# A change to a kernel

A Trainium2 kernel in raw Bass. Each change is traced through the code before it is run; then its result is given, and at the end why.

## The inputs

From the reference program:

~~~python
D_MODEL = 1024
BATCH = 1
SEQ = 256
DEPTH = 2
DEC_BATCH = 8
DEC_SEQ = 16
PAST_LEN = 128
CHUNK = 64
H_A = 4
DH_A = 64
H_B = 4
DK_B = 64
DV_B = 128
GATE_RANK = 16
GATE_TAU = 16.0
GLA_BLOCK = 64
H_C = 4
DH_C = 64
H_IDX = 4
D_IDX = 64
TOPK_MAX = 256
D_FF = 2816
SB_BLOCK = 128
DSA_BLOCK = 64
MACARON_W = 0.5
EPS = 1e-6
MIX_WIDTH = H_A * DH_A + H_B * DV_B + H_C * DH_C
IN_COLS = (H_A * DH_A, H_A * DH_A, H_A * DH_A,
           H_B * DK_B, H_B * DK_B, H_B * DV_B, H_B * DV_B, GATE_RANK,
           H_C * DH_C, DH_C, DH_C, H_IDX * D_IDX, D_IDX, H_IDX)
D_IN = sum(IN_COLS)
SPLIT_POINTS = tuple(int(v) for v in np.cumsum(IN_COLS)[:-1])
kernel_name = 'hybrid_stream_encoder_step'
_drawn_inputs = setup_inputs
def setup_inputs(seed: int = 0) -> dict:
    key = jax.random.key(seed)
    ks = jax.random.split(key, 24)
    nrm = lambda k, shape, s: jax.random.normal(k, shape, jnp.float32) * s
    return {
        'x_prompt': nrm(ks[0], (BATCH, SEQ, D_MODEL), 1.0),
        'x_sample': nrm(ks[1], (DEC_BATCH, DEC_SEQ, D_MODEL), 1.0),
        'cache_k_sb': nrm(ks[2], (DEPTH, DEC_BATCH, PAST_LEN, H_A, DH_A), 1.0),
        'cache_v_sb': nrm(ks[3], (DEPTH, DEC_BATCH, PAST_LEN, H_A, DH_A), 1.0),
        'cache_k_dsa': nrm(ks[4], (DEPTH, DEC_BATCH, PAST_LEN, DH_C), 1.0),
        'cache_v_dsa': nrm(ks[5], (DEPTH, DEC_BATCH, PAST_LEN, DH_C), 1.0),
        'cache_k_idx': nrm(ks[6], (DEPTH, DEC_BATCH, PAST_LEN, D_IDX), 1.0),
        'state_gla': nrm(ks[7], (DEPTH, DEC_BATCH, H_B, DK_B, DV_B), 0.5),
        'c_prompt': nrm(ks[8], (BATCH, D_MODEL), 1.0),
        'c_sample': nrm(ks[9], (DEC_BATCH, D_MODEL), 1.0),
        'w_ada': nrm(ks[10], (DEPTH, D_MODEL, 9 * D_MODEL), 0.5 * D_MODEL ** -0.5),
        'b_ada': nrm(ks[11], (DEPTH, 9 * D_MODEL), 0.01),
        'norm_gains': 1.0 + nrm(ks[12], (DEPTH, 6, D_MODEL), 0.05),
        'w_ffn1_in': nrm(ks[13], (DEPTH, D_MODEL, 2 * D_FF), D_MODEL ** -0.5),
        'w_ffn1_out': nrm(ks[14], (DEPTH, D_FF, D_MODEL), D_FF ** -0.5),
        'w_ffn2_in': nrm(ks[15], (DEPTH, D_MODEL, 2 * D_FF), D_MODEL ** -0.5),
        'w_ffn2_out': nrm(ks[16], (DEPTH, D_FF, D_MODEL), D_FF ** -0.5),
        'w_in': nrm(ks[17], (DEPTH, D_MODEL, D_IN), D_MODEL ** -0.5),
        'w_gla_gate': nrm(ks[18], (DEPTH, GATE_RANK, H_B * DK_B), GATE_RANK ** -0.5),
        'b_gla_gate': nrm(ks[19], (DEPTH, H_B * DK_B), 0.1),
        'gla_norm': 1.0 + nrm(ks[20], (DEPTH, H_B * DV_B), 0.05),
        'w_out': nrm(ks[21], (DEPTH, MIX_WIDTH, D_MODEL), MIX_WIDTH ** -0.5),
    }
def setup_inputs(seed=0):
    import zlib
    import numpy as np
    out = dict(_drawn_inputs(seed))
    spreads = {}
    factors = {}
    for name, (base, spread) in spreads.items():
        noise = np.random.default_rng([zlib.crc32(name.encode()), seed]).standard_normal(out[name].shape)
        drawn = base * np.exp(spread * noise) if base else spread * noise
        out[name] = __import__('jax').numpy.asarray(drawn.astype(out[name].dtype))
    for name, factor in factors.items():
        out[name] = (out[name] * factor).astype(out[name].dtype)
    return out
~~~

## The kernel

This version passes the check below. Parts that the changes do not touch are left out, as marked.

~~~python
from contextlib import ExitStack
import concourse.bass as bass
from concourse import mybir
ALU = mybir.AluOpType
ACT = mybir.ActivationFunctionType
F32 = mybir.dt.float32
F32R = mybir.dt.float32r
AX = mybir.AxisListType.X
P = 128
EPS = 1e-6
MACARON_W = 0.5
GATE_TAU = 16.0
# ... lines 13 to 18 left out
        self.sem = ctx.enter_context(nc.semaphore(name))
        self.per_layer, self.step, self.start, self.before = per_layer, step, start, before
    def credit(self, engine):
        engine.sem_inc(self.sem, self.start)
    def at(self, layer, n):
        return layer * (self.per_layer * self.step) + (n * self.step + (self.start + self.before * self.step))
def encoder_program(nc, T):
    x_prompt, x_sample = T["x_prompt"], T["x_sample"]
    _, SEQ, D = x_prompt.shape
    B, S, _ = x_sample.shape
    DEPTH, _, PAST, HA, DH = T["cache_k_sb"].shape
    HB, DK, DV = T["state_gla"].shape[2:]
# ... lines 31 to 37 left out
    NP, NS = SEQ, B * S
    N = NP + NS
    TT = N // P
# ... lines 41 to 46 left out
    PAIRS = B // 2
# ... lines 48 to 51 left out
    QA, KA, VA, QB, KB, VB, RB, QC, QI, KV, KI = 0, 2, 4, 6, 8, 10, 14, 18, 20, 22, 23
    NU = 24
# ... lines 54 to 57 left out
    TM_KA, TM_VA, TM_VB, TM_KV, TM_KI = 0, 256, 512, 1024, 1152
    TM_W = 128 * len(TM_TILES)
    U_F1IN, U_F1OUT = 0, KF
    U_WIN = U_F1OUT + KF // 2
    U_WOUT = U_WIN + NU // 2
# ... lines 63 to 97 left out
    with ExitStack() as ctx:
# ... lines 99 to 126 left out
        ident = place("ident", [P, P])
        stat = place("stat", [P, 8 * TT])
        ones_v = place("ones_v", [P, P])
# ... lines 130 to 149 left out
        qa_bd = [t[:, 0:B * 32].rearrange("p (b r) -> p b r", r=32) for t in (rstd, sumsq)]
        snT = sq[:].rearrange("p a n -> p (a n)")[:, 0:PAIRS * P].rearrange("p (i r) -> p i r", r=P)
# ... lines 152 to 173 left out
        y = put("y", [P, KD, NP])
# ... lines 175 to 186 left out
        U = put("U", [P, NU, N])
        TM = put("TM", [P, TT, TM_W])
# ... lines 189 to 192 left out
        k_sb_raw = nc.alloc_sbuf_tensor_at("k_sb_raw", [P, B, 2 * P], F32, offset=stage_at)
        kc_raw = nc.alloc_sbuf_tensor_at("kc_raw", [P, B, 2, DH], F32, offset=stage_at + 8192)
        ki_raw = nc.alloc_sbuf_tensor_at("ki_raw", [P, B, 2, DH], F32, offset=stage_at + 12288)
        assert stage_end - stage_at == 16384
        put = overlay(phase)
        kcT = put("kcT", [P, B, P])
        kiT = put("kiT", [P, B, P])
        vc_past = put("vc_past", [P, B, 2, DH])
        qc_bd = put("qc_bd", [P, 2, B, 32])
        qi_bd = put("qi_bd", [P, 2, B, 32])
# ... lines 203 to 211 left out
        relu_s = put("relu_s", [P, PAIRS, NK])
        w_sel = scaled[:, 0:P]
        put = overlay(score_at[0])
        dsa_sw = put("dsa_sw", [P, PAIRS, NK])
        dsa_wT = nc.alloc_sbuf_tensor_at("dsa_wT", [P, HA, N], F32, offset=stage_at + 8192)
        dsa_swT = nc.alloc_sbuf_tensor_at("dsa_swT", [P, PAIRS, P], F32, offset=stage_at + 8192 + HA * N * 4)
        dsa_out = nc.alloc_sbuf_tensor_at("dsa_out", [P, 2, N], F32, offset=stage_at + 8192)
        k_rows = nc.alloc_sbuf_tensor_at("k_rows", [P, 4, 256], F32, offset=stage_at + 8192 + 2 * N * 4)
        gstate = nc.alloc_sbuf_tensor_at("gstate", [P, B, 2, DV], F32, offset=stage_at)
        put = overlay(phase)
        kaT = put("kaT", [P, 2, B, P])
        va_past = put("va_past", [P, B, 2 * P])
        put("apart", [P, 2, B, 32])
        rest = put("rest", [P, HA, N + 2])
        rest_s = put("rest_s", [P, PAIRS, NK + 1])
        last_std = put("last_std", [P, N])
        put = overlay(phase)
        sb_wT = put("sb_wT", [P, HA, N])
        sb_swT = put("sb_swT", [P, PAIRS, P])
# ... lines 231 to 236 stand in the diff
        gla_out = put("gla_out", [P, HB, N])
        assert U_WOUT % 2 == 1
        att = nc.alloc_sbuf_tensor_at("att", [P, TT, HB * P], F32, offset=w_split_at[0])
        first_sqs = nc.alloc_sbuf_tensor_at("first_sqs", [P, 2, N], F32, offset=w_split_at[1])
        gla_sqs = [first_sqs[:, 0, :], first_sqs[:, 1, :], kc_dup[:], ki_dup[:]]
# ... lines 242 to 246 left out
        q_dec = U[:, QB:QB + 4, :].rearrange("p (c e) n -> p c e n", e=2)
# ... lines 248 to 250 left out
        ps = ctx.enter_context(nc.psum_tensor("ps", [P, 8, 512], F32))
        def sig(name, per_layer, step=1, start=0, before=0):
            return Signal(ctx, nc, name, per_layer, step, start, before)
        sem = lambda name: ctx.enter_context(nc.semaphore(name))
# ... lines 255 to 268 left out
        hi_ready = sig("hi_ready", UNITS)
        lo_ready = sig("lo_ready", UNITS, start=2)
        unit_used = sig("unit_used", UNITS, start=2)
# ... lines 272 to 317 left out
        v_cache_landed = [sig(f"v_cache_landed{i}", n, 16) for i, n in enumerate((2, 1))]
# ... lines 319 to 335 left out
        keep_ready = sig("keep_ready", 5)
        weights_ready = sig("weights_ready", 10)
        dsa_added = sig("dsa_added", 1)
        dsa_tr = sig("dsa_tr", HA + 1)
        dsa_act_copied = sig("dsa_act_copied", 1)
        dsa_dve_copied = sig("dsa_dve_copied", 1)
        new_copied = sig("new_copied", 1)
        dsa_out_copied = sig("dsa_out_copied", 2)
        dsa_hi = sig("dsa_hi", 1)
# ... lines 345 to 350 stand in the diff
        gate_mm = sig("gate_mm", 1, start=1)
        gate_split = sig("gate_split", 1)
        softplus_ready = sig("softplus_ready", 1)
        cum_ready = sig("cum_ready", 1)
        decay_ready = sig("decay_ready", 1)
        decay_exp = sig("decay_exp", 1)
# ... lines 357 to 366 left out
        gla_mm = sig("gla_mm", HB)
        gla_sq = sig("gla_sq", HB)
        gla_mean_mm = sig("gla_mean_mm", HB)
        gla_std = sig("gla_std", HB)
        gla_copied = sig("gla_copied", HB)
        gla_gated = sig("gla_gated", HB)
        gla_f32 = sig("gla_f32", HB)
        gla_hi = sig("gla_hi", HB)
        gla_lo = sig("gla_lo", HB)
# ... lines 376 to 379 left out
        def sample_view(rows, h, bank):
            return ps[rows, bank, :].rearrange("p (b c h t) -> p c h b t", c=2, h=2, t=S)[:, :, h, :, :]
        def gla_banks(h):
            c, e = h // 2, h % 2
            return ps[:, 4 + 2 * c, e * NP:(e + 1) * NP], ps[:, 5 + 2 * c, e * NS:(e + 1) * NS]
# ... lines 385 to 387 left out
        DSA_PV_BANK, SB_PV_BANK = 5, 2
        DSA_SAMPLE_BANK, SB_SAMPLE_BANK = 4, 1
# ... lines 390 to 394 left out
        def per_seq(component):
            return mod[:, component, :, 1:NSEQ].unsqueeze(3).broadcast_to([P, KD, B, S])
# ... lines 397 to 405 left out
        def prompt_chunk(f):
            return ps[:, PT_BANK[f // 2], (f % 2) * NP:(f % 2) * NP + NP]
# ... lines 408 to 502 left out
        def _(pool):
# ... lines 504 to 547 left out
            for l in range(DEPTH):
# ... lines 549 to 604 left out
                for half in range(2):
                    pool.dma_start(vc_past[:, :, half, :],
                                   T["cache_v_dsa"][l].rearrange("b p d -> p b d")).then_inc(v_cache_landed[0].sem, 16)
# ... lines 608 to 642 left out
                pool.wait_ge(pv_mm.sem, pv_mm.at(l, 3))
                pass_gate()
                pool.dma_start(va_past[:], T["cache_v_sb"][l].rearrange("b p h d -> p b (h d)")).then_inc(v_cache_landed[1].sem, 16)
                pool.wait_ge(tm_copied.sem, tm_copied.at(l, 6))
                pass_gate()
                for name, col, width in (("k_sb", TM_KA, 256), ("v_sb", TM_VA, 256), ("k_dsa", TM_KV, 64),
# ... lines 649 to 651 left out
                    pool.dma_start(dst, TM[:, 0:2, col:col + width]).then_inc(rows_stored.sem, 16)
                    dst = T[f"new_{name}_s"][l]
                    dst = dst.rearrange("b s h d -> (b s) (h d)") if width == 256 else dst.rearrange("b s d -> (b s) d")
                    pool.dma_start(dst, TM[:, 2, col:col + width]).then_inc(rows_stored.sem, 16)
# ... lines 656 to 660 left out
                for h in range(HB):
# ... lines 662 to 664 left out
                    pool.wait_ge(gla_copied.sem, gla_copied.at(l, h + 1))
# ... lines 666 to 673 left out
                pool.wait_ge(gla_gated.sem, gla_gated.at(l, HB))
                pool.wait_ge(gla_mm.sem, gla_mm.at(l, HB))
                pool.wait_ge(rows_stored.sem, rows_stored.at(l, 10))
                pool.wait_ge(states_stored.sem, states_stored.at(l, 4))
                pool.wait_ge(unit_used.sem, unit_used.at(l, U_WOUT + 2))
# ... lines 679 to 686 left out
        def _(act):
# ... lines 688 to 698 left out
            def ada(n, bank=ADA_BANK, rows=ada_rows):
                act.wait_ge(ada_used, n * 4 + 4)
                act.wait_ge(ada_tr, n)
                act.activation(rows[:], ps[:, bank, 0:256], ACT.Copy).then_inc(ada_rows_ready, 1)
            def ada_pair(n):
                act.wait_ge(ada_used, 4 * n + 8)
                act.wait_ge(ada_tr, n)
                act.activation(ada_rows[:], ps[:, ADA_BANK, 0:256], ACT.Copy).then_inc(ada_rows_ready, 1)
                act.activation(ada_rows_b[:], ps[:, ADA_BANK_B, 0:256], ACT.Copy).then_inc(ada_rows_ready, 1)
# ... lines 708 to 711 left out
            act.activation(first_hi[:], w_raw[0][:], ACT.Copy).then_inc(hi_ready.sem, 1)
# ... lines 713 to 715 left out
            act.activation(ada_rows[:, 0:P], ps[:, ADA_BANK, 0:P], ACT.Copy).then_inc(left_rows_ready, 1)
            for l in range(DEPTH):
                def split_hi(u, slot):
                    act.wait_ge(raw_landed[slot].sem, raw_landed[slot].at(l, 0) + (u // 2 + 1) * 32)
                    act.wait_ge(unit_used.sem, unit_used.at(l, 0) + (u - 1))
                    act.activation(w_hi[slot][:], w_raw[slot][:], ACT.Copy).then_inc(hi_ready.sem, 1)
                def split_first_hi(u, units_done):
                    act.wait_ge(raw_landed[u % 2].sem, raw_landed[u % 2].at(l, 0) + (u // 2 + 1) * 32)
                    act.wait_ge(unit_used.sem, unit_used.at(l, units_done))
                    act.activation(first_hi[:], w_raw[u % 2][:], ACT.Copy).then_inc(hi_ready.sem, 1)
                def split_hi_in_loop(j, u):
# ... lines 727 to 729 left out
                    act.activation(w_hi[slot][:], w_raw[slot][:], ACT.Copy).then_inc(hi_ready.sem, 1)
                def modulate(nth):
                    folded = ((FOLD_HEAD, FOLD_F2)[l], FOLD_F1[l], FOLD_GAP1[l])[nth]
                    act.wait_ge(gain_folded, folded)
                    for f in range(KD):
                        if nth == 0 and l == 0 and f == 0:
                            act.wait_ge(left_mod_ready, 1)
                        if nth == 0 and l == 0 and f == KD // 2:
                            act.wait_ge(ada_used, 8)
                            act.activation(ada_rows[:, P:2 * P], ps[:, ADA_BANK, 0:P], ACT.Copy).then_inc(ada_rows_ready, 1)
# ... lines 740 to 820 left out
                def w_in_unit(n, meanwhile=None):
# ... lines 822 to 825 left out
                    act.activation(U[:, WIN_TILES[n], :], ps[:, win_bank(n), 0:N], ACT.Copy).then_inc(u_even.sem, 1)
# ... lines 827 to 834 left out
                def copy_kvi():
                    act.wait_ge(kvi_tr.sem, kvi_tr.at(l, 1))
                    act.activation(TM[:, 0:2, TM_KV:TM_W], ps[:, 4, :].rearrange("p (t n) -> p t n", n=256), ACT.Copy)
                    act.activation(TM[:, 2, TM_KV:TM_W], ps[:, 5, 0:256], ACT.Copy).then_inc(kvi_ready.sem, 1)
                    for dst, tile in ((ki_dup, KI), (kc_dup, KV)):
                        for rows in (slice(0, 64), slice(64, 128)):
                            ins = act.activation(dst[rows, :], U[0:64, tile, :], ACT.Copy)
# ... lines 842 to 847 left out
                def copy_dsa_keys():
                    for g in range(4):
                        act.wait_ge(kt_tr.sem, kt_tr.at(l, g + 1))
                        act.activation((kcT, kiT)[g // 2][:, 4 * (g % 2):4 * (g % 2) + 4, :],
                                       ps[:, (6, 7, 4, 5)[g], :].rearrange("p (b k) -> p b k", k=P), ACT.Copy).then_inc(kt_ready.sem, 1)
# ... lines 853 to 856 left out
                def exponentials():
# ... lines 858 to 865 left out
                    for i in range(PAIRS):
# ... lines 867 to 869 left out
                def decays_and_dsa_weights():
# ... lines 871 to 875 left out
                    for h in range(2):
                        act.wait_ge(dsa_tr.sem, dsa_tr.at(l, h + 1))
                        act.activation(dsa_wT[:, h, :], ps[:, 4 + h, 0:N], ACT.Copy)
                    act.activation(dsa_swT[:, 0:2, :], ps[:, 4:6, N:N + P], ACT.Copy).then_inc(dsa_act_copied.sem, 1)
                def new_weights(bank, ready):
                    for i in range(PAIRS):
                        rows = slice(32 * i, 32 * i + 32)
                        ins = act.activation(snT[rows, i, :], ps[rows, bank, 0:P], ACT.Copy)
                    ins.then_inc(ready.sem, 1)
                def copy_new_and_values():
                    act.wait_ge(dsa_tr.sem, dsa_tr.at(l, HA + 1))
                    new_weights(7, new_copied)
                    act.wait_ge(pv_mm.sem, pv_mm.at(l, 2))
                    for c in range(2):
                        ins = act.activation(dsa_out[:, c, 0:NP], ps[:, DSA_PV_BANK + c, 0:NP], ACT.Copy)
# ... lines 891 to 893 left out
                def copy_sample_values_and_rows():
                    act.wait_ge(pv_mm.sem, pv_mm.at(l, 3))
                    for h in range(2):
                        rows = slice(64 * h, 64 * h + 64)
                        ins = act.activation(dsa_out[rows, :, NP:N].rearrange("p c (b t) -> p c b t", t=S),
                                             sample_view(rows, h, DSA_SAMPLE_BANK), ACT.Copy)
                    ins.then_inc(dsa_out_copied.sem, 1)
                    act.wait_ge(krow_tr.sem, krow_tr.at(l, 1))
                    act.activation(k_rows[:, 0:2, :], ps[:, 1, :].rearrange("p (t n) -> p t n", n=256), ACT.Copy)
# ... lines 903 to 905 left out
                def mix_prompts(c):
                    act.wait_ge(pv_mm.sem, pv_mm.at(l, 3 + c + 1))
                    act.activation(act_hi[:, c, 0:NP], ps[:, SB_PV_BANK + c, 0:NP], ACT.Copy).then_inc(mix_hi.sem, 1)
                def mix_samples():
                    act.wait_ge(pv_mm.sem, pv_mm.at(l, 6))
                    for h in range(2):
                        rows = slice(64 * h, 64 * h + 64)
                        ins = act.activation(act_hi[rows, 0:2, NP:N].rearrange("p c (b t) -> p c b t", t=S),
                                             sample_view(rows, h, SB_SAMPLE_BANK), ACT.Copy)
                    ins.then_inc(mix_hi.sem, 1)
                def copy_tm(n):
                    g, t = n // TT, n % TT
                    act.wait_ge(tm_tr.sem, tm_tr.at(l, n + 1))
                    act.activation(TM[:, t, 512 * g:512 * g + 512], ps[:, TM_BANK[n], :], ACT.Copy).then_inc(tm_copied.sem, 1)
# ... lines 920 to 932 left out
                w_in_unit(10, copy_new_and_values)
                w_in_unit(11, copy_sample_values_and_rows)
                act.drain()
                act.activation(act_hi[:, 6:8, :], dsa_out[:], ACT.Copy).then_inc(dsa_hi.sem, 1)
                for h in range(HA):
                    act.wait_ge(z_mm.sem, z_mm.at(l, 5 + h + 1))
# ... lines 939 to 944 stand in the diff
                def copy_turned(h):
                    act.wait_ge(wt_tr.sem, wt_tr.at(l, h + 1))
                    act.activation(sb_wT[:, h, :], ps[:, SB_TURN_BANK[h], 0:N], ACT.Copy).then_inc(wt_ready.sem, 1)
                def square_and_scale(h):
                    act.wait_ge(gla_mm.sem, gla_mm.at(l, h + 1))
                    prompt, sample = gla_banks(h)
                    act.activation(gla_sqs[h][:, 0:NP], prompt, ACT.Square)
                    act.activation(gla_sqs[h][:, NP:N], sample, ACT.Square).then_inc(gla_sq.sem, 1)
                    gain = params_t[:, 120 + h:121 + h]
# ... lines 954 to 975 stand in the diff
                    act.activation(act_hi[:, 2 + h, :], gla_out[:, h, :], ACT.Copy).then_inc(gla_hi.sem, 1)
                    if h == 1:
                        split_hi(U_WOUT + 2, (U_WOUT + 2) % 2)
                split_hi(U_WOUT + 3, (U_WOUT + 3) % 2)
                act.wait_ge(gla_lo.sem, gla_lo.at(l, HB))
                for n in range(2):
# ... lines 982 to 984 left out
                    act.activation(gate_tok[:, n, :], ps[:, 6:8, :].rearrange("p a n -> p (a n)"), ACT.Copy).then_inc(gate_read.sem, 1)
                    if n == 0:
                        split_first_hi(U_F2IN, U_WOUT + 1)
# ... lines 988 to 1006 left out
        def _(dve):
# ... lines 1008 to 1040 left out
            samples_4d = lambda t: t.rearrange("p (f b t) -> p f b t", f=KD, t=S)
# ... lines 1042 to 1061 left out
            for l in range(DEPTH):
# ... lines 1063 to 1068 left out
                def split_prompt(nth, f):
                    dve.wait_ge(y_ready.sem, y_ready.at(l, nth * KD + f + 1))
                    dve.tensor_tensor(act_lo[:, f, 0:NP], y[:, f, :], act_hi[:, f, 0:NP].bitcast(F32),
                                      ALU.subtract).then_inc(act_ready.sem, 1)
                half_tok = lambda a: own_tok[2][:, a * 512:(a + 1) * 512]
                def scale_half(norm, a):
                    banks = SAMPLE_BANKS_F2 if norm % 3 == 2 else SAMPLE_BANKS
                    dve.wait_ge(sample_tr.sem, sample_tr.at(0, norm))
                    four = lambda t: t.rearrange("p (f b t) -> p f b t", f=KD // 2, t=S)
                    dve.tensor_tensor(four(half_tok(a)), four(ps[:, banks[a], :]), per_seq(3 * (norm % 3) + 1)[:, half_of(a)], ALU.mult)
                    dve.drain()
                def shift_half(nth, a):
                    four = half_tok(a).rearrange("p (f b t) -> p f b t", f=KD // 2, t=S)
                    dve.tensor_tensor(four, four, per_seq(3 * nth)[:, half_of(a)], ALU.add)
                    dve.drain()
                def high_half(a):
                    dve.tensor_copy(act_hi[:, half_of(a), NP:N], half_tok(a).rearrange("p (f n) -> p f n", f=KD // 2))
                    dve.drain()
                def low_half(a):
                    dve.tensor_tensor(act_lo[:, half_of(a), NP:N], half_tok(a).rearrange("p (f n) -> p f n", f=KD // 2),
# ... lines 1089 to 1174 left out
                def spread_gate(nth):
                    dve.drain()
                    dve.tensor_copy(spare_tok[:].rearrange("p (f b t) -> p f b t", f=KD, t=S), per_seq(3 * nth + 2)).then_inc(gate_spread.sem, 1)
# ... lines 1178 to 1344 left out
                def select_own_weights():
                    prompt_rounds(5)
                    dve.wait_ge(wsel_mm.sem, wsel_mm.at(l, 1))
                    dve.tensor_tensor(w_sel[:].rearrange("p (i k) -> p i k", k=32), ps[:, 6, 0:P].rearrange("p (i k) -> p i k", k=32),
                                      own_step[:].unsqueeze(1).broadcast_to([P, PAIRS, 32]), ALU.mult).then_inc(wsel_ready.sem, 1)
# ... lines 1350 to 1369 left out
                def prompt_weights():
                    dve.wait_ge(z_mm.sem, z_mm.at(l, 5))
                    dve.tensor_reduce(small[:, 16:20], ps[:, 4:4 + PAIRS, 0:NK], AX, ALU.max)
# ... lines 1373 to 1383 left out
                def sample_weights():
# ... lines 1385 to 1387 left out
                    dve.tensor_tensor(dsa_sw[:], dsa_sw[:], small[:, 32:36].unsqueeze(2).broadcast_to([P, PAIRS, NK]),
# ... lines 1389 to 1460 left out
                dve.tensor_tensor(keep_s[:, :, PAST:NK], keep_s[:, :, PAST:NK], sb_mask[:].unsqueeze(1).broadcast_to([P, PAIRS, 32]), ALU.max)
                dve.drain()
                for i in range(PAIRS):
                    dve.tensor_tensor_scan(rest_s[:, i, 0:NK][:, ::-1], keep_s[:, i, :][:, ::-1], ones_row[:, 0:NK], 1.0, ALU.mult, ALU.mult)
                dve.drain()
                dve.tensor_tensor(keep_s[:], rest_s[:, :, 1:NK + 1], rest_s[:, :, 0:NK], ALU.subtract).then_inc(weights_ready.sem, 1)
                def invert_gla_std(h):
                    dve.wait_ge(gla_std.sem, gla_std.at(l, h + 1))
                    dve.reciprocal(gla_stds[h], gla_stds[h])
                    dve.drain()
                def gla_low(h):
                    dve.wait_ge(gla_hi.sem, gla_hi.at(l, h + 1))
                    dve.tensor_tensor(act_lo[:, 2 + h, :], gla_out[:, h, :], act_hi[:, 2 + h, :].bitcast(F32),
                                      ALU.subtract).then_inc(gla_lo.sem, 1)
                dve.wait_ge(dsa_hi.sem, dsa_hi.at(l, 1))
# ... lines 1476 to 1483 stand in the diff
                    for c in range(2):
                        end = NP + S * b + S - 1
                        ins = dve.scalar_tensor_tensor(out=gstate_new[:, b, c, :], in0=gstate[:, b, c, :],
                                                       scalar=decay[:, c, end:end + 1],
                                                       in1=ps[:, 4 + b // 2, (b % 2 * 2 + c) * P:(b % 2 * 2 + c + 1) * P],
# ... lines 1489 to 1496 stand in the diff
                    dve.tensor_tensor(gla_out[:, h, :], gla_out[:, h, :], gla_stds[h], ALU.mult).then_inc(gla_f32.sem, 1)
                    if h >= 1:
                        gla_low(h - 1)
                gla_low(HB - 1)
                dve.wait_ge(rows_stored.sem, rows_stored.at(l, 10))
                dve.wait_ge(states_stored.sem, states_stored.at(l, 4))
                spread_gate(1)
                split_lo(U_WOUT + 3, (U_WOUT + 3) % 2)
# ... lines 1505 to 1532 left out
        def _(pe):
# ... lines 1534 to 1537 left out
            for f in range(KD):
                m = pe.transpose(ps[:, 6, 32 * f:32 * f + 32], c_rows[:, f * P:(f + 1) * P], ident[0:32, 0:32])
            m.then_inc(cT_mm, 1)
            pe.wait_ge(head_landed.sem, head_landed.at(0, 0))
            pe.matmul(ps[:, 7, 384:408], head, ident[0:24, 0:24], start=True, stop=True).then_inc(head_tr.sem, 1)
            def transpose_samples(banks=SAMPLE_BANKS, chunks=range(KD)):
                for f in chunks:
                    m = pe.transpose(ps[:, banks[f // 4], (f % 4) * P:(f % 4 + 1) * P], own_tok[2][:, f * P:(f + 1) * P], ident[:])
                return m
            def transpose_prompts(t, chunks):
                for f in chunks:
                    m = pe.transpose(prompt_chunk(f)[:, t * P:(t + 1) * P], own_tok[t][:, f * P:(f + 1) * P], ident[:])
# ... lines 1550 to 1575 left out
            def ada_transpose(n, bank=ADA_BANK_B, rows=ada_rows):
                pe.wait_ge(ada_rows_ready, n + 1)
                for j in range(2):
                    m = pe.transpose(ps[:, bank, j * P:(j + 1) * P], rows[:, j * P:(j + 1) * P], ident[:])
# ... lines 1580 to 1598 left out
            pe.transpose(ps[:, ADA_BANK_B, 0:P], ada_rows[:, 0:P], ident[:]).then_inc(left_tr, 1)
            shift_rows(2)
            def right_shift(f):
                if f == 1:
                    shift_rows(3)
                if f == 2:
                    pe.wait_ge(ada_rows_ready, 2)
                    pe.wait_ge(left_mod_ready, 1)
                    pe.transpose(ps[:, ADA_BANK_B, 0:P], ada_rows[:, P:2 * P], ident[:]).then_inc(ada_tr, 1)
            for l in range(DEPTH):
# ... lines 1609 to 1735 left out
                def after_first_f1():
                    pe.wait_ge(params_landed.sem, params_landed.at(l, 1))
                    pe.transpose(ps[:, 0, 0:P], params[:], ident[:]).then_inc(params_tr.sem, 1)
                    if l == 0:
                        pe.wait_ge(consts_ready, 1)
                        pe.matmul(ps[:, 1, 0:32], spread[0:32, :], sb_mask_c[:], start=True, stop=True)
                        pe.matmul(ps[:, 1, 32:64], spread[0:32, :], ident[0:32, 0:32], start=True, stop=True).then_inc(const_mm, 1)
                    else:
                        ada_transpose_pair(N_GAP3)
                def after_first_f2():
                    if l < LAST:
                        pe.wait_ge(head_landed.sem, head_landed.at(l, 1))
                        pe.matmul(ps[:, 1, 0:24], head, ident[0:24, 0:24], start=True, stop=True).then_inc(head_tr.sem, 1)
# ... lines 1749 to 1803 left out
                def scores_prompt(h, bank, q_tile, key, done):
# ... lines 1805 to 1807 left out
                    pe.matmul(ps[:, bank, P:N], U[rows, q_tile + c, P:NP], key(c)[rows, 0:NP], start=True, stop=True).then_inc(done.sem, 1)
# ... lines 1809 to 1835 left out
                def index_samples():
                    pe.wait_ge(kt_ready.sem, kt_ready.at(l, 4))
                    pe.wait_ge(bd_ready.sem, bd_ready.at(l, 1))
                    scores_samples([qi_bd[:, c, :, :] for c in range(2)], lambda c, b: kiT[:, b, :],
                                   lambda c, i: ki_dup[:, NP + 32 * i:NP + 32 * i + 32], first_bank=4).then_inc(idx_s_mm.sem, 1)
                    pe.matmul(ps[:, 6, 0:P], head_rows[WI_ROW:WI_ROW + 4, :], U[WI_ROW:WI_ROW + 4, KI, NP:N], start=True, stop=True).then_inc(wsel_mm.sem, 1)
# ... lines 1842 to 1856 left out
                def dsa_samples():
                    pe.wait_ge(dsa_added.sem, dsa_added.at(l, 1))
                    scores_samples([qc_bd[:, c, :, :] for c in range(2)], lambda c, b: kcT[:, b, :],
                                   lambda c, i: kc_dup[:, NP + 32 * i:NP + 32 * i + 32], off, first_bank=4).then_inc(z_mm.sem, 1)
                def turn_dsa_weights():
# ... lines 1862 to 1864 left out
                    for h in range(HA):
                        pe.transpose(ps[:, 4 + h, N:N + P], dsa_sw[:, h, 0:PAST], ident[:])
                        for j in range(3):
                            m = pe.transpose(ps[:, 4 + h, j * P:(j + 1) * P], dsa_w[:, h, j * P:(j + 1) * P], ident[:])
                        m.then_inc(dsa_tr.sem, 1)
                def turn_new_weights(sw, bank, done):
                    for i in range(PAIRS):
                        m = pe.matmul(ps[32 * i:32 * i + 32, bank, 0:P], sw[:, i, PAST:NK], ident[:], start=True, stop=True)
                    m.then_inc(done.sem, 1)
                def turn_gla_keys():
# ... lines 1875 to 1877 left out
                    for t in range(TT):
                        for c in range(2):
                            m = pe.transpose(ps[:, (1, 7)[t // 2], (t % 2 * 2 + c) * P:(t % 2 * 2 + c + 1) * P], k_out[:, c, t * P:(t + 1) * P], ident[:])
                    m.then_inc(krow_tr.sem, 1)
                    turn_rows(5, 11)
                def prompt_values(wT, bank, c, v_prompt):
                    for h2 in range(2):
                        h = 2 * c + h2
                        out = ps[64 * h2:64 * h2 + 64, bank + c, :]
                        pe.matmul(out[:, 0:P], v_prompt(0, h), wT[:, h, 0:P], start=True, stop=True)
                        pe.matmul(out[:, P:NP], v_prompt(0, h), wT[:, h, P:2 * P], start=True, stop=False)
                        m = pe.matmul(out[:, P:NP], v_prompt(1, h), wT[:, h, 2 * P:N], start=False, stop=True)
                    m.then_inc(pv_mm.sem, 1)
                def sample_values(bank, swT, v_past, v_new, parts):
                    width = 64 // parts
                    for c in range(parts):
                        new_w = snT.rearrange("p i (b2 r) -> p (i b2) r", b2=2)[:, :, width * c:width * c + width]
                        out = ps[:, bank, :].rearrange("p (b r) -> p b r", b=B)[:, :, width * c:width * c + width]
                        pe.matmul(out, v_new(c), new_w, start=(c == 0), stop=False, skip_group_check=True)
                    for b in range(B):
                        i, b2 = b // 2, b % 2
                        for c in range(parts):
                            cols = slice(64 * b2 + 32 * c, 64 * b2 + 32 * c + width)
                            out = ps[:, bank, 64 * b + 32 * c:64 * b + 32 * c + width]
                            m = pe.matmul(out, v_past(c, b), swT[:, i, cols], start=False, stop=(b == B - 1), skip_group_check=True)
                    m.then_inc(pv_mm.sem, 1)
                def dsa_values():
# ... lines 1905 to 1907 left out
                    for c in range(2):
                        prompt_values(dsa_wT, DSA_PV_BANK, c, lambda t, h: TM[:, t, TM_KV + 64:TM_KV + 128])
                    turn_rows(3, 10)
                    turn_rows(4, 10)
                def dsa_sample_values():
                    pe.wait_ge(new_copied.sem, new_copied.at(l, 1))
                    pe.wait_ge(v_cache_landed[0].sem, v_cache_landed[0].at(l, 2))
                    sample_values(DSA_SAMPLE_BANK, dsa_swT, lambda c, b: vc_past[:, b, :, :].rearrange("p a d -> p (a d)"),
# ... lines 1916 to 1934 left out
                for kind, tiles in enumerate(((0, 1), (2,))):
                    for t in tiles:
                        for h in range(HB):
# ... lines 1938 to 1943 left out
                def key_values(banks, tile, halves):
                    for half in range(2):
                        for c in range(2):
                            for e in range(2):
                                for g in range(4):
                                    rows = slice(32 * g, 32 * g + 32)
                                    at = (half * 2 + c) * P
                                    m = pe.matmul(ps[64 * e:64 * e + 64, banks + g, at:at + P],
                                                  k_rows[rows, halves + half, P * c + 64 * e:P * c + 64 * e + 64],
                                                  TM[rows, tile(half), TM_VB + (2 * c + e) * P:TM_VB + (2 * c + e + 1) * P], start=True, stop=True)
# ... lines 1954 to 1962 left out
                def turn_weights(h):
                    pe.wait_ge(weights_ready.sem, weights_ready.at(l, 5 + h + 1))
                    for j in range(3):
                        m = pe.transpose(ps[:, SB_TURN_BANK[h], j * P:(j + 1) * P], keep[:, h, j * P:(j + 1) * P], ident[:])
                    m.then_inc(wt_tr.sem, 1)
                pe.wait_ge(gstate_landed.sem, gstate_landed.at(l, 2))
                pe.wait_ge(q_dec_ready.sem, q_dec_ready.at(l, 1))
                for c in range(2):
                    pe.wait_ge(keep_ready.sem, keep_ready.at(l, 2 * c + 2))
                    for t in range(TT):
                        for e in range(2):
                            h = 2 * c + e
                            prompt, sample = gla_banks(h)
                            out = prompt[:, t * P:(t + 1) * P] if t < 2 else sample
                            pe.matmul(out, TM[:, t, TM_VB + h * P:TM_VB + (h + 1) * P],
# ... lines 1978 to 2014 stand in the diff
                pe.wait_ge(dsa_lo.sem, dsa_lo.at(l, 1))
                pe.wait_ge(mix_lo.sem, mix_lo.at(l, 2))
                for tile in (0, 1, 2):
                    if tile == 1:
                        pe.wait_ge(mix_lo.sem, mix_lo.at(l, 3))
                    if tile == 2:
                        pe.wait_ge(states_ready.sem, states_ready.at(l, NBP + 1))
                    for kc in range(2):
                        m = tile_products(U_WOUT % 2, tile, act_hi, act_lo, WOUT_CHUNKS[0] + kc, kc, kc == 0, False)
                m.then_inc(unit_used.sem, 1)
                gates_to_tokens(1, 0)
                split_ready(U_WOUT + 1)
                for kc in range(2):
                    for tile in TILES:
                        m = tile_products((U_WOUT + 1) % 2, tile, act_hi, act_lo, WOUT_CHUNKS[1] + kc, kc, False, False)
# ... lines 2030 to 2032 left out
                last_two(U_WOUT + 2, WOUT_CHUNKS[2:4], act_hi, act_lo, 1, gla_ready, lambda: gates_to_tokens(1, 1))
# ... lines 2034 to 2075 left out
~~~

## The check

Each version is built for the chip and then run in the instruction-level simulator with its race detector on. The run must end, and the outputs must be finite and agree with the reference within bounds. A version can fail by a data race, a semaphore race, a deadlock, NaN or inf, wrong values, a read of memory that it has not written, or a refusal by the build. The simulator fills memory that was never written with NaN and refuses most reads of bytes that still belong to an earlier tile.

## Change 1, to the kernel above

~~~diff
--- before.py
+++ after.py
@@ -231,6 +231,7 @@
         gstate_new = put("gstate_new", [P, B, 2, DV])
         put = overlay(tile_at(VA))
         keep_s = put("keep_s", [P, PAIRS, NK])
+        sample_rows = keep_s[:].rearrange("p i k -> p (i k)")[:, 0:PAIRS * P]
         put = overlay(tile_at(VB))
         keep = put("keep", [P, HA, N])
         put = overlay(tile_at(QA))
@@ -345,6 +346,10 @@
         dsa_lo = sig("dsa_lo", 1)
         wt_tr = sig("wt_tr", 5)
         wt_ready = sig("wt_ready", 5)
+        att_read = sig("att_read", 2)
+        past_turned = sig("past_turned", 1)
+        sample_rows_mm = sig("sample_rows_mm", 1)
+        sample_rows_ready = sig("sample_rows_ready", 1)
         pv_mm = sig("pv_mm", 6)
         mix_hi = sig("mix_hi", 3)
         mix_lo = sig("mix_lo", 3)
@@ -939,6 +944,8 @@
                     act.activation(keep[:, h, :], ps[:, 4 + h, 0:N], ACT.Sigmoid, scale=-QSCALE).then_inc(keep_ready.sem, 1)
                 act.wait_ge(u_odd.sem, u_odd.at(l, NU // 2))
                 act.activation(U[:, RB:RB + 4, :], U[:, RB:RB + 4, :], ACT.Silu).then_inc(silu_r_ready.sem, 1)
+                act.wait_ge(att_read.sem, att_read.at(l, 2))
+                split_hi(U_WOUT + 1, (U_WOUT + 1) % 2)
                 act.wait_ge(z_mm.sem, z_mm.at(l, 10))
                 act.activation(keep_s[:, 0:3, :], ps[:, 0, 0:3 * NK].rearrange("p (i k) -> p i k", k=NK), ACT.Sigmoid, scale=-QSCALE)
                 act.activation(keep_s[:, 3, :], ps[:, 1, 0:NK], ACT.Sigmoid, scale=-QSCALE).then_inc(keep_ready.sem, 1)
@@ -954,22 +961,21 @@
                     act.activation(gla_out[:, h, 0:NP], prompt, ACT.Identity, scale=gain)
                     act.activation(gla_out[:, h, NP:N], sample, ACT.Identity, scale=gain).then_inc(gla_copied.sem, 1)
                 copy_turned(0)
+                square_and_scale(0)
                 copy_turned(1)
-                square_and_scale(0)
                 square_and_scale(1)
                 copy_turned(2)
+                square_and_scale(2)
                 copy_turned(3)
-                square_and_scale(2)
                 square_and_scale(3)
                 mix_prompts(0)
                 mix_prompts(1)
                 act.wait_ge(wt_tr.sem, wt_tr.at(l, 5))
-                act.activation(sb_swT[:], ps[:, 0, :].rearrange("p (i r) -> p i r", r=P), ACT.Copy)
+                act.activation(sb_swT[:], ps[:, 0, :].rearrange("p (i r) -> p i r", r=P), ACT.Copy).then_inc(past_turned.sem, 1)
                 new_weights(1, wt_ready)
                 for h in range(HB):
                     act.wait_ge(gla_mean_mm.sem, gla_mean_mm.at(l, h + 1))
                     act.activation(gla_stds[h], ps[:, 4 + h, 0:N], ACT.Sqrt, bias=eps_col).then_inc(gla_std.sem, 1)
-                split_hi(U_WOUT + 1, (U_WOUT + 1) % 2)
                 mix_samples()
                 for h in range(HB):
                     act.wait_ge(gla_f32.sem, gla_f32.at(l, h + 1))
@@ -1476,8 +1482,9 @@
                 dve.tensor_tensor(act_lo[:, 6:8, :], dsa_out[:], act_hi[:, 6:8, :].bitcast(F32), ALU.subtract).then_inc(dsa_lo.sem, 1)
                 mix_low_prompts(0)
                 mix_low_prompts(1)
-                invert_gla_std(0)
                 split_lo(U_WOUT + 1, (U_WOUT + 1) % 2)
+                dve.wait_ge(sample_rows_mm.sem, sample_rows_mm.at(l, 1))
+                dve.tensor_copy(sample_rows, ps[:, 0, :]).then_inc(sample_rows_ready.sem, 1)
                 mix_low_samples()
                 dve.wait_ge(kv_mm.sem, kv_mm.at(l, 2))
                 for b in range(B):
@@ -1489,8 +1496,7 @@
                                                        op0=ALU.mult, op1=ALU.add)
                 ins.then_inc(states_ready.sem, 1)
                 for h in range(HB):
-                    if h >= 1:
-                        invert_gla_std(h)
+                    invert_gla_std(h)
                     if h == 2:
                         split_lo(U_WOUT + 2, (U_WOUT + 2) % 2)
                     dve.wait_ge(gla_gated.sem, gla_gated.at(l, h + 1))
@@ -1978,37 +1984,66 @@
                                       att[:, t, h * P:(h + 1) * P], start=(t != 1 and e == 0), stop=False, skip_group_check=True)
                     for b in range(B):
                         out = ps[:, 5 + 2 * c, 0:2 * NS].rearrange("p (e n) -> p e n", e=2)[:, :, S * b:S * b + S]
-                        pe.matmul(out, gstate[:, b, c, :], q_dec[:, c, :, NP + S * b:NP + S * b + S],
-                                  start=False, stop=(b == B - 1), skip_group_check=True)
+                        m = pe.matmul(out, gstate[:, b, c, :], q_dec[:, c, :, NP + S * b:NP + S * b + S],
+                                      start=False, stop=(b == B - 1), skip_group_check=True)
+                    m.then_inc(att_read.sem, 1)
                 pe.wait_ge(states_ready.sem, states_ready.at(l, NBP))
                 pe.wait_ge(kt_ready.sem, kt_ready.at(l, 8))
                 pe.wait_ge(bd_ready.sem, bd_ready.at(l, 2))
                 scores_samples(qa_bd, lambda c, b: kaT[:, c, b, :], lambda c, i: U[:, KA + c, NP + 32 * i:NP + 32 * i + 32]).then_inc(z_mm.sem, 1)
-                turn_weights(0)
-                turn_weights(1)
-                for c in range(2):
+                def add_states(c):
                     for n in range(1, NBP):
                         out = ps[:, 4 + 2 * c, :].rearrange("p (e n) -> p e n", e=2)[:, :, LP * n:LP * n + LP]
                         m = pe.matmul(out, states[:, n - 1, c, :], q_dec[:, c, :, LP * n:LP * n + LP],
                                       start=False, stop=(n == NBP - 1), skip_group_check=True)
                     m.then_inc(gla_mm.sem, 2)
+                def sb_prompt_values(c):
+                    pe.wait_ge(wt_ready.sem, wt_ready.at(l, 2 * c + 2))
+                    prompt_values(sb_wT, SB_PV_BANK, c, lambda t, h: TM[:, t, TM_VA + 64 * h:TM_VA + 64 * h + 64])
+                def gla_mean(h):
+                    pe.wait_ge(gla_copied.sem, gla_copied.at(l, h // 2 * 2 + 2))
+                    pe.matmul(ps[:, 4 + h, 0:N], ones_v[:], gla_sqs[h], start=True, stop=True).then_inc(gla_mean_mm.sem, 1)
+                def past_value_rows():
+                    pe.wait_ge(past_turned.sem, past_turned.at(l, 1))
+                    pe.wait_ge(v_cache_landed[1].sem, v_cache_landed[1].at(l, 1))
+                    for i in range(PAIRS):
+                        for b2 in range(2):
+                            for c in range(2):
+                                at = 64 * b2 + 32 * c
+                                m = pe.matmul(ps[at:at + 32, 0, i * P:(i + 1) * P], sb_swT[:, i, at:at + 32],
+                                              va_past[:, 2 * i + b2, P * c:P * c + P], start=True, stop=True)
+                    m.then_inc(sample_rows_mm.sem, 1)
+                def new_values_and_turn():
+                    pe.wait_ge(wt_ready.sem, wt_ready.at(l, 5))
+                    for c in range(2):
+                        new_w = snT.rearrange("p i (b2 r) -> p (i b2) r", b2=2)[:, :, 32 * c:32 * c + 32]
+                        out = ps[:, SB_SAMPLE_BANK, :].rearrange("p (b r) -> p b r", b=B)[:, :, 32 * c:32 * c + 32]
+                        pe.matmul(out, TM[:, 2, TM_VA + P * c:TM_VA + P * c + P], new_w, start=(c == 0), stop=False,
+                                  skip_group_check=True)
+                    pe.wait_ge(sample_rows_ready.sem, sample_rows_ready.at(l, 1))
+                    for i in range(PAIRS):
+                        m = pe.matmul(ps[:, SB_SAMPLE_BANK, i * P:(i + 1) * P], sample_rows[:, i * P:(i + 1) * P], ident[:],
+                                      start=False, stop=(i == PAIRS - 1), skip_group_check=True)
+                    m.then_inc(pv_mm.sem, 1)
+                turn_weights(0)
+                add_states(0)
+                turn_weights(1)
+                add_states(1)
                 pe.wait_ge(keep_ready.sem, keep_ready.at(l, 5))
                 turn_weights(2)
+                sb_prompt_values(0)
                 turn_weights(3)
-                for c in range(2):
-                    pe.wait_ge(wt_ready.sem, wt_ready.at(l, 2 * c + 2))
-                    prompt_values(sb_wT, SB_PV_BANK, c, lambda t, h: TM[:, t, TM_VA + 64 * h:TM_VA + 64 * h + 64])
+                gla_mean(0)
+                gla_mean(1)
+                sb_prompt_values(1)
+                gla_mean(2)
                 pe.wait_ge(weights_ready.sem, weights_ready.at(l, 10))
                 for i in range(PAIRS):
                     pe.transpose(ps[:, 0, i * P:(i + 1) * P], keep_s[:, i, 0:PAST], ident[:])
                 turn_new_weights(keep_s, 1, wt_tr)
-                for h in range(HB):
-                    pe.wait_ge(gla_copied.sem, gla_copied.at(l, h // 2 * 2 + 2))
-                    pe.matmul(ps[:, 4 + h, 0:N], ones_v[:], gla_sqs[h], start=True, stop=True).then_inc(gla_mean_mm.sem, 1)
-                pe.wait_ge(wt_ready.sem, wt_ready.at(l, 5))
-                pe.wait_ge(v_cache_landed[1].sem, v_cache_landed[1].at(l, 1))
-                sample_values(SB_SAMPLE_BANK, sb_swT, lambda c, b: va_past[:, b, P * c:P * c + P],
-                              lambda c: TM[:, 2, TM_VA + P * c:TM_VA + P * c + P], 2)
+                gla_mean(3)
+                past_value_rows()
+                new_values_and_turn()
                 pe.wait_ge(gla_std.sem, gla_std.at(l, HB))
                 key_values(4, lambda half: 2, 2)
                 split_ready(U_WOUT)
~~~

### Trace

1. The hunks in order.
- Hunk 1: alias `sample_rows`, columns 0:512 of `keep_s` (tiles at VA).
- Hunk 2: semaphores `att_read` (2 per layer), `past_turned`, `sample_rows_mm`, `sample_rows_ready` (1 each).
- Hunk 3: ACT `split_hi(U_WOUT + 1, ...)` moves up, behind `att_read`.
- Hunk 4: ACT alternates `copy_turned` and `square_and_scale`. The `sb_swT` copy increments `past_turned`. The old `split_hi` goes.
- Hunks 5 and 6: DVE drops the early `invert_gla_std(0)`, adds the copy of bank 0 to `sample_rows`, and inverts every std in the loop.
- Hunk 7: PE increments `att_read`, reorders turns, states, prompt values and means, and replaces `sample_values` by row products in bank 0 plus a turn into bank 1.

2. Shapes of the alias. `keep_s` is [P, 4, NK]. `sample_rows` takes 512, equal to `ps[:, 0, :]`. Two VA tiles hold 768. The alias fits.

3. Are the row products the right numbers? For i=0, b2=0, c=0: `at` = 0, lhsT `sb_swT[:, 0, 0:32]` gives M=32, rhs `va_past[:, 0, 0:128]` gives N=128, into partitions 0:32, columns 0:128. Middle, i=1, b2=1, c=0: `at` = 64, sequence 3, columns 128:256. Last, i=3, b2=1, c=1: `at` = 96, sequence 7, value columns 128:256, bank columns 384:512. Every (quadrant, i) pair is written once, 16 in all. Each uses start=True; the Trainium skill (PSUM) says this clears bits over bank × written quadrants, not data, so finished blocks survive. Output partitions 0/32/64/96 with M=32 are legal column tiles, and K=128 leaves one row tile.

4. Is the turn right? `matmul(out, sample_rows_i, ident)` gives out[d, r] = row r, value d, at column 128i + r. With r = 64*b2 + 32*c + q that is 64b + 32c + q, the column of the old `ps[:, bank, 64 * b + 32 * c : ...]`. Partition d is the value dimension, as before. The values match.

5. Accumulation in bank 1. c=0 of the new values starts with start=True and writes columns 64b + 0:32; c=1 writes 64b + 32:64 with clear bits, so it overwrites. All 512 columns then have bits set, and four turns with start=False add once each. The old code had the same two starting products with width 64//2 = 32. Closed by `start=(c == 0)`.

6. Bank 0 hand-offs. The past-weight transposes are read by the `sb_swT` copy, which increments `past_turned`; PE waits for it before overwriting. DVE waits `sample_rows_mm` before reading, and PE waits `sample_rows_ready` before it goes on, so later PE writes to bank 0 follow the read. Bank 1: `new_weights(1, wt_ready)` reads it and gives count 5; PE waits 5 before new values. `snT` is complete at the same count.

7. Does the DVE copy overwrite `keep_s` still being read? The readers are the transposes and `turn_new_weights`, both issued before `past_value_rows` on PE. Matmuls complete in program order by the Trainium skill (TensorE), so `sample_rows_mm` covers them.

8. `va_past` lifetime. In the phase overlay `sb_wT` holds 1536 floats, `sb_swT` 512, and `gstate_new` starts at 2048, exactly where `va_past` starts after `kaT` (2048). DVE writes `gstate_new` after `mix_low_samples`, which depends on `mix_samples`, which waits `pv_mm` 6. That count comes after the row products on PE. `v_cache_landed[1]` is still waited before the read. `sb_wT` over `kaT` is safe: `copy_turned(0)` follows `turn_weights(0)`, which follows the sample scores.

9. Turn banks. `SB_TURN_BANK` is in a line left out. Heads 0 and 1 turn before `keep_ready` 5, while ACT may still read banks 0 and 1, and banks 4 to 7 hold gla sums, so they need 2 and 3; heads 2 and 3 turn after it, head 2 without waiting for `wt_ready`, hence likely 0 and 1. `sb_prompt_values(0)` writes bank 2 after `wt_ready` 2, when both 2 and 3 are read. `sb_prompt_values(1)` waits `wt_ready` 4, which also frees banks 0 and 1 for the `keep_s` transposes.

10. Gla banks. `gla_mean(0)` and `gla_mean(1)` write banks 4 and 5 after `gla_copied` 2, so both heads of c=0 have been read. `gla_mean(2)` and (3) wait 4 before banks 6 and 7. `add_states(1)` writes bank 6 while ACT may read banks 4 and 5: no shared bank.

11. Early `split_hi(U_WOUT + 1)`, slot 0. Its region at `w_split_at[0]` carries `att`. `att_read` reaches 2 after c=1's last product, behind every att read on PE. The `unit_used` bound is `at(l, 0) + U_WOUT`, units through the last w_in one, used already. `att_read` comes before z_mm 10 on PE, which ACT awaited next anyway, so that wait adds no cycle. The raw landing depends on a DMA queue whose lines are left out.

12. Does the early split hit `first_sqs` at `w_split_at[1]`? Previously hi of this unit came after all `gla_mean_mm` waits, and lo after hi, so both were protected. Definition left out. `U_WOUT` odd puts U_WOUT in slot 1, and no visible ACT line splits it after w_in, so its halves are already held while `first_sqs` is live; `w_split_at[1]` therefore looks like slot 0's low half. ACT's hi write then touches only `w_split_at[0]`; att is 6144 bytes there.

13. Then DVE's `split_lo(U_WOUT + 1)` is the danger: may it overwrite `first_sqs` before PE reads it? It follows `mix_low_prompts(1)`, needing the second mix_hi, from `mix_prompts(1)`, which waits `pv_mm` 5. On PE, `gla_mean(0)` and `gla_mean(1)` are issued before `sb_prompt_values(1)`, so their reads are complete. ACT's squares precede `mix_prompts` too. Closed by that PE order.

14. Deadlock walk. ACT: turned 0, square 0 (`gla_mm` 2 from `add_states(0)`), turned 1, square 1 (`add_states(0)`), turned 2, square 2 (`add_states(1)`), turned 3, square 3. PE: turn 0, states 0, turn 1, states 1, turn 2, values 0 (needs turned 1), turn 3, means 0 and 1 (need square 1), values 1 (needs turned 3), mean 2 (needs square 3), keep_s transposes, mean 3, rows (need `past_turned`, after mix_prompts and wt_tr 5). DVE gives `weights_ready` before these waits; its `sample_rows_mm` wait precedes nothing that PE's row products need. ACT's `mix_samples` needs `pv_mm` 6, which needs only DVE's copy. No cycle.

15. The std move. `invert_gla_std(h)` waits `gla_std` h+1 and runs before each use in the loop, once per h. Where `gla_stds` lies is left out; ACT writes it after `wt_tr` 5, so old `keep_s` readers are finished. Only an unseen overlap with `sample_rows` would matter.

16. Weighing: arithmetic, banks and counts close. The riskiest new access is the low split over `first_sqs`, closed by `gla_mean(0)`/`gla_mean(1)` preceding `sb_prompt_values(1)`. Remaining doubt is in left-out placements. The forecast is a pass.

Verdict before the run: it passes the check (chance of passing: 83 in 100).

### Result

The version passed the check. It also gave the right result on a Trainium2 chip.

## Why change 1 passed

A near version failed with a data race:

~~~text
RaceCondition: Single-core race (core 0)
READ(att_141) without proper synchronization with prior op WRITE(w_hi0_54) which is Activation instruction #211, but this READ is only synchronized with Activation instructions through #207.
Prior Instruction I-1690 : ACT Activation wait:S[unit_used]>=47 out=[dt.float32r@w_hi0_54_set:[[2048, 128], [1, 2048]]] in=[dt.float32@w_raw0_52_set:[[2048, 128], [1, 2048]], 0, 1, 0] func=ActivationFunctionType.Copy  update:S[hi_ready]++1
[cut]
~~~

From that version to this one (the hunks that bear on the fault; 2 others are left out):

~~~diff
--- before.py
+++ after.py
@@ -347,4 +347,5 @@
         wt_tr = sig("wt_tr", 5)
         wt_ready = sig("wt_ready", 5)
+        att_read = sig("att_read", 2)
         past_turned = sig("past_turned", 1)
         sample_rows_mm = sig("sample_rows_mm", 1)
@@ -944,4 +945,5 @@
                 act.wait_ge(u_odd.sem, u_odd.at(l, NU // 2))
                 act.activation(U[:, RB:RB + 4, :], U[:, RB:RB + 4, :], ACT.Silu).then_inc(silu_r_ready.sem, 1)
+                act.wait_ge(att_read.sem, att_read.at(l, 2))
                 split_hi(U_WOUT + 1, (U_WOUT + 1) % 2)
                 act.wait_ge(z_mm.sem, z_mm.at(l, 10))
@@ -1983,6 +1985,7 @@
                     for b in range(B):
                         out = ps[:, 5 + 2 * c, 0:2 * NS].rearrange("p (e n) -> p e n", e=2)[:, :, S * b:S * b + S]
-                        pe.matmul(out, gstate[:, b, c, :], q_dec[:, c, :, NP + S * b:NP + S * b + S],
-                                  start=False, stop=(b == B - 1), skip_group_check=True)
+                        m = pe.matmul(out, gstate[:, b, c, :], q_dec[:, c, :, NP + S * b:NP + S * b + S],
+                                      start=False, stop=(b == B - 1), skip_group_check=True)
+                    m.then_inc(att_read.sem, 1)
                 pe.wait_ge(states_ready.sem, states_ready.at(l, NBP))
                 pe.wait_ge(kt_ready.sem, kt_ready.at(l, 8))
~~~

The easiest place to break is the early `split_hi(U_WOUT + 1, ...)`. It writes `w_hi[0]`, and `att`, at `w_split_at[0]`, is still the moving operand of PE's GLA products. The near version issued that split without `act.wait_ge(att_read.sem, att_read.at(l, 2))`. Apart from the `raw_landed` wait in `split_hi`, its write waited only for `S[unit_used]>=47`. With `U_WOUT` = 22 + 11 + 12 = 45 and `start=2`, that is 2 + 45, the first layer's bound. It covers weight units, and says nothing of `att`. The message names READ(att_141) against WRITE(w_hi0_54), Activation #211; the reader is likely the matmul with `att[:, t, h * P:(h + 1) * P]`, since the message does not print it.

Here each c ends with `m.then_inc(att_read.sem, 1)` on the last matmul of its sequence loop. Count 2 follows every `att` read, because the Trainium skill (TensorE) states that MATMULs complete in program order. The rule is from code and message: bytes reused by another engine under another name need a wait that covers their last reader.

The low split would be the other reuse, if `w_split_at[1]` is slot 0's low half, which the printed lines do not show. By the printed order, `gla_mean(0)` and `gla_mean(1)` precede `sb_prompt_values(1)`, whose count 5 `mix_prompts(1)` awaits. In bank 1, `start=(c == 0)` clears once, then the turns add.

The trace in hindsight. The forecast was right. Step 11 decided it: `att_read` 2 lies behind every `att` read. The near message supports this, and confirms that `w_hi0` and `att` share bytes. Step 14 is false where it says `pv_mm` 6 "needs only DVE's copy": PE also waits for `past_turned`, `v_cache_landed[1]` and `wt_ready` 5. The ACT signals come before `mix_samples`, so the absence of a cycle stands.

Steps 9 (`SB_TURN_BANK`), 12 (`w_split_at[1]`), 13 (body of `mix_low_prompts`) and 15 (place of `gla_stds`) rested on left-out lines. The pass shows no fault there, but does not confirm the guessed placements. Step 16 ranked the low split riskiest; the near run failed on the high split over `att`.

To carry over. When a weight split is moved earlier, list every tensor that shares bytes with it and check that a wait or an explicit drain, at the split or earlier on its engine, covers the last reader of each, since a counter of used weight units does not cover reads that PE issues after the last counted unit.
